# A change to a kernel

A Trainium2 kernel in raw Bass. Each change is traced through the code before it is run; then its result is given, and at the end why.

## The inputs

From the reference program:

~~~python
D_MODEL = 1024
BATCH = 1
SEQ = 256
DEPTH = 2
CHUNK = 64
N_MIXERS = 2
N_A = (DEPTH + 1) // 2
N_B = DEPTH // 2
NORM_EPS = 1e-6
MLA_HEADS = 8
QK_NOPE = 128
QK_ROPE = 64
QK_HEAD = QK_NOPE + QK_ROPE
V_HEAD = 128
Q_LORA = 384
KV_LORA = 256
ROPE_BASE = 10000.0
Q_BLOCK = 128
LRU_WIDTH = D_MODEL
LRU_HEADS = 8
LRU_BLOCK = LRU_WIDTH // LRU_HEADS
CONV_WIDTH = 4
LRU_C = 8.0
DENSE_FF = 2816
N_EXPERTS = 8
TOP_K = 2
EXPERT_FF = 3584
MAX_POS_OFFSET = 8192
kernel_name = "hybrid_mla_rglru_moe_stream_encoder"
~~~

The reference program's inputs, by name, type and shape:

~~~text
x: float32 [1, 256, 1024]
positions: int32 [1, 256]
norm_mix: float32 [2, 1024]
norm_ffn: float32 [2, 1024]
mla_w_in: float32 [1, 1024, 704]
mla_g_qa: float32 [1, 384]
mla_w_qb: float32 [1, 384, 1536]
mla_g_kva: float32 [1, 256]
mla_w_kvb: float32 [1, 256, 2048]
mla_g_qn: float32 [1, 192]
mla_g_kn: float32 [1, 192]
mla_w_o: float32 [1, 1024, 1024]
lru_w_in: float32 [1, 1024, 2048]
lru_b_in: float32 [1, 2048]
lru_conv_w: float32 [1, 4, 1024]
lru_conv_b: float32 [1, 1024]
lru_w_gate_a: float32 [1, 8, 128, 128]
lru_b_gate_a: float32 [1, 8, 128]
lru_w_gate_i: float32 [1, 8, 128, 128]
lru_b_gate_i: float32 [1, 8, 128]
lru_lambda: float32 [1, 1024]
lru_w_out: float32 [1, 1024, 1024]
lru_b_out: float32 [1, 1024]
ffn_w1: float32 [1, 1024, 2816]
ffn_w3: float32 [1, 1024, 2816]
ffn_w2: float32 [1, 2816, 1024]
moe_w_router: float32 [1, 1024, 8]
moe_b_router: float32 [1, 8]
moe_w1: float32 [1, 8, 1024, 3584]
moe_w3: float32 [1, 8, 1024, 3584]
moe_w2: float32 [1, 8, 3584, 1024]
~~~

## The kernel

This version passes the check below. Parts that the changes do not touch are left out, as marked.

~~~python
from contextlib import ExitStack
import numpy as np
import concourse.bass as bass
from concourse import mybir
ALU = mybir.AluOpType
ACT = mybir.ActivationFunctionType
AX = mybir.AxisListType
F32 = mybir.dt.float32
F32R = mybir.dt.float32r
I32 = mybir.dt.int32
U32 = mybir.dt.uint32
P = 128
BANK = 512
SBUF_BASE, SBUF_END = 16512, 229344
NORM_EPS = 1e-6
ROPE_BASE = 10000.0
# ... lines 17 to 23 stand in the diff
TWO_PI_B = round((2 * np.pi - TWO_PI_A) * 2 ** 21) / 2 ** 21
TWO_PI_C = float(2 * np.pi - TWO_PI_A - TWO_PI_B)
ROUND_MAGIC = 12582912.0
PI_FLOOR = 3.1415925
class Region:
    def __init__(self, nc, base, size):
        self.nc, self.base, self.at, self.end = nc, base, base, base + size
    def take(self, name, shape, dtype=F32):
        size = 4 * int(np.prod(shape[1:]))
        tensor = self.nc.alloc_sbuf_tensor_at(name, shape, dtype, offset=self.at)
        self.at += (size + 31) // 32 * 32
        assert self.at <= self.end, (name, self.at, self.end)
        return tensor
    def skip(self, size):
        part = Region(self.nc, self.at, size)
        self.at += size
        assert self.at <= self.end
        return part
class Chain:
    def __init__(self, engine, sem):
        self.engine, self.sem, self.count = engine, sem, 0
# ... lines 45 to 52 left out
def encoder_trunk(nc, x, positions, norm_mix, norm_ffn, mla_w_in, mla_g_qa, mla_w_qb, mla_g_kva,
# ... lines 54 to 69 left out
    KQ, KKV = Q_LORA // P, KV_LORA // P
    FF = ffn_w1.shape[2]
    LRU_HEADS, E = lru_w_gate_a.shape[1], moe_w1.shape[1]
    EFF = moe_w1.shape[3]
    assert (TT, KD, HEADS, NOPE, ROPE, V_HEAD, E, LRU_HEADS) == (2, 8, 8, 128, 64, 128, 8, 8)
# ... lines 75 to 82 left out
    U_KV = [add((0, rows_of(w_kvb, 0, KKV, slice(i * 1024, (i + 1) * 1024)))) for i in range(2)]
    U_Q = [add((0, rows_of(w_qb, 0, KQ, slice(i * BANK, (i + 1) * BANK)))) for i in range(3)]
    U_WO = [add((0, rows_of(w_o, 2 * i, 2))) for i in range(4)]
    N_ATT = len(units)
    FSTEPS = FF // 256
    assert FF == 256 * FSTEPS
    U_F1, U_F3, U_F2 = {}, {}, {}
    for s in range(FSTEPS + 1):
        cols = slice(s * 256, (s + 1) * 256)
        if s < FSTEPS:
            U_F1[s] = add((0, rows_of(ffn_w1[0], 0, KD, cols)))
        if s:
            U_F2[s - 1] = add((0, rows_of(ffn_w2[0], 2 * (s - 1), 2)))
        if s < FSTEPS:
# ... lines 97 to 107 left out
    U_X, U_G, U_GA, U_O = {}, {}, {}, {}
    for kind, s in lru_steps:
        if kind == "X":
            U_X[s] = add((0, rows_of(lru_w_in[0], 0, KD, slice(D + s * 256, D + (s + 1) * 256))))
        elif kind == "G":
            U_G[s] = add((0, rows_of(lru_w_in[0], 0, KD, slice(s * 256, (s + 1) * 256))))
        elif kind == "O":
            U_O[s] = add((0, rows_of(lru_w_out[0], 2 * s, 2)))
        else:
            U_GA[s] = add((0, lru_w_gate_a[0, 2 * s:2 * s + 2].rearrange("h i j -> i h j")),
                          (256, lru_w_gate_i[0, 2 * s:2 * s + 2].rearrange("h i j -> i h j")))
    N_PRE = len(units)
    width = [max(c + p.shape[1] * p.shape[2] for c, p in u) for u in units]
    MSTEPS = EFF // BANK
    assert EFF == MSTEPS * BANK
    M_W1, M_W3, M_W2 = {}, {}, {}
    body_units = []
    for t in range(MSTEPS + 1):
        if t < MSTEPS:
            for name, table in (("w1", M_W1), ("w3", M_W3)):
                for half in range(2):
                    table[t, half] = len(body_units)
                    body_units.append((name, t, half))
        if t:
            for half in range(2):
# ... lines 133 to 148 stand in the diff
    sbuf = Region(nc, SBUF_BASE, SBUF_END - SBUF_BASE)
    res = sbuf.take("residual", [P, TT, D])
    act_hi = sbuf.take("act_hi", [P, KD * SEQ], F32R)
# ... lines 152 to 161 stand in the diff
    cols = sbuf.take("vector_cols", [P, P])
    ones = sbuf.take("ones", [P, P])
    before = sbuf.take("before", [P, P])
    slot_ids = sbuf.take("slot_ids", [P, 2 * P])
    expert_ids = sbuf.take("expert_ids", [P, E])
    w_router = sbuf.take("w_router", [P, KD, E])
    b_router = sbuf.take("b_router", [P, E])
    sumsq = sbuf.take("sumsq", [P, 8])
    rstd = sbuf.take("rstd", [P, 8])
    minus_half = sbuf.take("minus_half", [P, 16])
    rank = sbuf.take("rank", [P, TT, E])
    gates = sbuf.take("gates", [P, TT, E])
    counts = sbuf.take("counts", [P, E], I32)
    slot_gate = sbuf.take("slot_gate", [P, 1])
    decay = sbuf.take("decay", [P, 2, LRU_HEADS])
    def over(base, size):
        return Region(nc, base, size)
    m = over(mid.base, 18432)
    trig = [m.take(f"trig{i}", [P, TT, HALF]) for i in range(4)]
    m = over(mid.base + 8192, 18432 - 8192)
    xn = m.take("x_normed", [P, TT, D])
    m = over(mid.base, 18432)
# ... lines 184 to 186 left out
    junk = over(mid.base + 8192, 8192).take("squares", [P, UNIT])
    m = over(mid.base, 18432)
# ... lines 189 to 191 left out
    m = over(mid.base, 18432)
# ... lines 193 to 208 left out
    m = over(mid.base, 18432)
# ... lines 210 to 213 left out
    m = over(mid.base, 18432)
# ... lines 215 to 225 left out
    far = over(raw_region.base + ATT_SLOTS * UNIT * 4, (RAW_SLOTS - ATT_SLOTS) * UNIT * 4)
# ... lines 227 to 236 left out
    act_junk = over(qT_at, 8192).take("act_squares", [P, UNIT])
# ... lines 238 to 272 left out
    with ctx:
        ps = ctx.enter_context(nc.psum_tensor("ps", [P, 8, BANK], F32))
        def sem(name):
            return ctx.enter_context(nc.semaphore(name))
        raw_landed = [sem(f"raw_landed{i}") for i in range(RAW_SLOTS)]
        hi_ready = sem("hi_ready")
        lo_ready = sem("lo_ready")
        unit_used = sem("unit_used")
# ... lines 281 to 296 left out
        lat_rstd, lat_turned = sem("lat_rstd"), sem("lat_turned")
        lat_hi_ready, lat_lo_ready = sem("lat_hi_ready"), sem("lat_lo_ready")
        kv0_copied, kv1_copied, q_copied = sem("kv0_copied"), sem("kv1_copied"), sem("q_copied")
# ... lines 300 to 333 left out
        def experts(engine, body, prologue=None, last=None, extra=None):
# ... lines 335 to 343 left out
            with engine.Fori(0, E) as e:
                n_tokens = engine.value_load(counts[0:1, bass.ds(e, 1)], min_val=0, max_val=SEQ)
                with engine.If(n_tokens > P):
                    (extra or body)(engine.snap(done, min_val=E, max_val=2 * E), e, P)
                    engine.reg_add(done, done, 1)
            return engine.snap(done, min_val=E, max_val=2 * E)
        def held(engine, value):
            return value if isinstance(value, int) else engine.snap(value)
        def y_parts(s):
            if s < LSTEPS - 2:
                return ly_hi[:], ly_lo[:]
# ... lines 355 to 387 stand in the diff
                    sp.dma_start(dst, src).then_inc(raw_landed[slot_of(g)], 16)
            def body(n, e, off):
                base = sp.snap(n * N_BODY)
                w1, w3, w2 = (w[0, bass.ds(e, 1)] for w in (moe_w1, moe_w3, moe_w2))
                for u, (name, t, half) in enumerate(body_units):
                    if name == "w2":
                        r0 = t * BANK + half * 256
                        src = w2[:, r0:r0 + 256, :].rearrange("o (k p) n -> p (o k) n", p=P)
                    else:
                        w = w1 if name == "w1" else w3
                        src = w[:, half * 512:half * 512 + 512, t * BANK:(t + 1) * BANK]
# ... lines 399 to 405 stand in the diff
                sp.wait_ge(res_ready, sp.snap(done * 4 + (R_PRE + 2 * (i + 1))))
                sp.dma_start(out[0, i * P:(i + 1) * P, :], res[:, i, :]).then_inc(out_sem, 16)
            sp.wait_ge(out_sem, 16 * TT)
        @block.gpsimd
        def _(pool):
            own = Chain(pool, pool_own)
            def power(dst, src, n, scale, bias, done):
# ... lines 413 to 420 left out
            pool.affine_select(out=ident[:], in_=ident[:], compare_op=ALU.not_equal, fill=1.0,
                               base=0, pattern=[[-1, P]], channel_multiplier=1).then_inc(const_ready, 1)
# ... lines 423 to 438 left out
            own.step(pool.affine_select(out=before[:], in_=before[:], compare_op=ALU.is_gt, fill=0.0,
                                        base=0, pattern=[[1, P]], channel_multiplier=-1))
            own.step(pool.memset(mask[0:P // 2, P // 2:P], NEG))
            own.step(pool.iota(slot_ids[:], pattern=[[1, 2 * P]], base=0, channel_multiplier=0,
                               allow_small_or_imprecise_dtypes=True))
            own.step(pool.iota(expert_ids[:], pattern=[[1, E]], base=0, channel_multiplier=0,
# ... lines 445 to 457 left out
            own.settle()
            power(rsh[:, 0, :], ssh[:, 0, :], 16, 1.0 / QK_HEAD, NORM_EPS, head_rstd)
            pool.wait_ge(head_sq_act, 16)
            pool.wait_ge(head_sq, TT + 16)
            power(rsh[:, 1, :], ssh[:, 1, :], 16, 1.0, QK_HEAD * NORM_EPS, head_rstd)
            for i in range(1, 4):
                norm(i)
# ... lines 465 to 471 stand in the diff
                pe.matmul(dst, a[0], b[0], start=start, stop=False)
                pe.matmul(dst, a[0], b[1], start=False, stop=False)
                return pe.matmul(dst, a[1], b[0], start=False, stop=stop)
            def parts(pair, *index):
                return tuple(t[index] for t in pair)
            acts = (act_hi, act_lo)
            def token_block(k, i):
# ... lines 479 to 483 left out
            def use(g):
                pe.wait_ge(lo_ready, g + 1)
# ... lines 486 to 503 left out
            for j, g in enumerate(U_WIN):
# ... lines 505 to 513 left out
                ins.then_inc(unit_used, 1)
# ... lines 515 to 525 left out
            for j, g in enumerate(U_KV):
# ... lines 527 to 535 left out
                ins.then_inc(unit_used, 1)
            for j, g in enumerate(U_Q):
# ... lines 538 to 544 left out
                ins.then_inc(unit_used, 1)
# ... lines 546 to 548 left out
            for b in range(12):
# ... lines 550 to 553 left out
                elif b >= 8:
# ... lines 555 to 557 left out
                for kk in range(2):
                    for i in range(TT):
                        if b < 4:
                            src = qn[:, i, 2 * b + kk, 0:NOPE]
                        elif b < 8:
                            src = kn[:, i, 2 * (b - 4) + kk, :]
                        elif b < 10:
# ... lines 565 to 608 left out
            def into_residual(g, chunk_parts, first, last):
                use(g)
                if last:
                    for i in range(TT):
                        for c in range(2):
# ... lines 614 to 616 left out
                            ins.then_inc(unit_used if (i, c) == (TT - 1, 1) else sum_ready, 1)
# ... lines 618 to 624 left out
                ins.then_inc(unit_used, 1)
# ... lines 626 to 629 left out
            def ffn_up(g, s, which):
# ... lines 631 to 637 left out
                ins.then_inc(unit_used, 1)
            def ffn_down(s):
# ... lines 640 to 642 left out
                into_residual(U_F2[s], lambda kk, i: (f_hi[:, kk * SEQ + i * P:kk * SEQ + (i + 1) * P],
                                                      f_lo[:, kk * SEQ + i * P:kk * SEQ + (i + 1) * P]),
                              s == 0, s == FSTEPS - 1)
            for s in range(FSTEPS + 1):
                if s < FSTEPS:
# ... lines 648 to 651 left out
                    ffn_up(U_F1[s], s, 0)
                if s:
                    ffn_down(s - 1)
                if s < FSTEPS:
                    ffn_up(U_F3[s], s, 1)
            turn_norm(2)
            def lru_in(g, s, bank):
                use(g)
                for c in range(2):
                    for k in range(KD):
                        if g == U_X[0] and c == 0:
# ... lines 663 to 665 left out
                ins.then_inc(unit_used, 1)
# ... lines 667 to 672 left out
            def lru_gates(s):
                use(U_GA[s])
                pe.wait_ge(xc_lo_ready, s + 1)
                for a in range(2):
                    for c in range(2):
                        ins = product(ps[:, 6 + a, c * SEQ:(c + 1) * SEQ], cols_of(U_GA[s], a * 256 + c * P, P),
                                      (lc_hi[:, c, :], lc_lo[:, c, :]), True, True)
                ins.then_inc(unit_used, 1)
# ... lines 681 to 693 left out
            for kind, s in lru_steps:
                if kind == "X":
# ... lines 696 to 699 left out
                    lru_in(U_X[s], s, 4)
                elif kind == "G":
                    if s:
                        pe.wait_ge(gate_ready, 2 * s)
                    lru_in(U_G[s], s, 5)
                elif kind == "GA":
# ... lines 706 to 734 left out
            def gather(base):
                pe.wait_ge(sel_ready, base + 2)
# ... lines 737 to 744 left out
            def scatter(base, number):
                pe.wait_ge(selT_ready, number)
                for i in range(TT):
                    for b in range(2):
                        pe.wait_ge(y_lo_split, base + (b + 1))
# ... lines 750 to 753 left out
            def one_pass(n, e, kind):
                u_base, t_base = held(pe, n * N_BODY), held(pe, n * MSTEPS)
                h_base, s_base = held(pe, n * 2), held(pe, n * 4)
                selT_count = held(pe, n + 1)
                def split(u):
                    pe.wait_ge(lo_ready, u_base + (N_PRE + u + 1))
                def up(table, t, half, bank):
                    u = table[t, half]
                    split(u)
                    for k in range(4):
                        kk = 4 * half + k
                        ins = product(ps[:, bank, :], (in_hi[:, kk * P:(kk + 1) * P], in_lo[:, kk * P:(kk + 1) * P]),
                                      cols_of(N_PRE + u, k * BANK, BANK), kk == 0, kk == KD - 1)
                    ins.then_inc(unit_used, 1)
# ... lines 768 to 772 left out
                def down(t):
                    pe.wait_ge(hT_lo_ready, t_base + (t + 1))
                    for half in range(2):
                        u = M_W2[t, half]
                        split(u)
                        for k in range(2):
                            c = 2 * half + k
                            for b in range(2):
                                ins = product(ps[:, 4 + b, :], (hT_hi[:, c * P:(c + 1) * P], hT_lo[:, c * P:(c + 1) * P]),
                                              cols_of(N_PRE + u, k * D + b * BANK, BANK),
                                              t == 0 and c == 0, t == MSTEPS - 1 and c == 3)
                        ins.then_inc(unit_used, 1)
                if kind == "extra":
                    pe.wait_ge(res_ready, s_base + (R_PRE + 4))
                    gather(h_base)
                for t in range(MSTEPS):
# ... lines 789 to 791 left out
                    elif t == 1 and kind != "extra":
                        pe.wait_ge(res_ready, s_base + (R_PRE + 2))
                    up(M_W1, t, 0, bank)
                    if t == 0:
                        pe.wait_ge(in_lo_ready, h_base + 2)
                    up(M_W1, t, 1, bank)
                    if t == 0 and kind != "extra":
# ... lines 799 to 808 left out
                    up(M_W3, t, 0, bank + 1)
                    up(M_W3, t, 1, bank + 1)
                    if t == 1 and kind != "extra":
# ... lines 812 to 815 left out
                if kind == "next":
                    gather(h_base + 2)
                down(MSTEPS - 1)
                if kind != "next":
                    scatter(h_base + 2, selT_count + 1)
            def first_tokens():
                pe.wait_ge(y_zeroed, 1)
                gather(0)
            experts(pe, lambda n, e, off: one_pass(n, e, "next"), first_tokens,
# ... lines 825 to 835 stand in the diff
                    act.wait_ge(x_landed, 16 * TT)
                else:
                    act.wait_ge(res_ready, 4 * i - 2)
                act.activation(xn[:, 0, :], res[:, 0, :], ACT.Square, accum_out=sumsq[:, 0:1]).then_inc(sq_act, 1)
            def norm_apply(i):
                act.wait_ge(rstd_ready, i + 1)
                act.activation(xn[:, 0, :], res[:, 0, :], ACT.Copy, scale=rstd[:, 0:1]).then_inc(xn0_ready, 1)
            def norm_hi(i, gain):
                for k in range(KD):
                    act.wait_ge(xn_turned, 4 * i + k // 2 + 1)
                    act.activation(act_hi[:, k * SEQ:(k + 1) * SEQ], ps[:, 4 + k // 2, k % 2 * SEQ:(k % 2 + 1) * SEQ],
                                   ACT.Copy, scale=cols[:, gain + k:gain + k + 1]).then_inc(act_hi_ready, 1)
# ... lines 848 to 850 left out
            for g in range(6):
                hi(g)
            act.wait_ge(unit_used, U_WIN[-1] + 1)
            for i in range(TT):
                act.wait_ge(rstd_ready, 1)
                for c in range(2):
                    w = CAT // 2
                    act.activation(hcat[:, i, c * w:(c + 1) * w], ps[:, 2 * i + c, 0:w], ACT.Copy,
                                   scale=rstd[:, i:i + 1]).then_inc(cat_ready, 1)
            hi(6)
            act.wait_ge(cols_ready, 3)
            for c in range(LAT):
                act.wait_ge(lat_turned, min(c // 2 * 2 + 2, LAT))
                act.activation(lat_hi[:, c, :], ps[:, 4 + c // 2, c % 2 * SEQ:(c % 2 + 1) * SEQ], ACT.Copy,
                               scale=cols[:, R_QA + c:R_QA + c + 1]).then_inc(lat_hi_ready, 1)
            act.wait_ge(cat_ready, 2 * TT)
            for i in range(TT):
                cat_junk = act_junk[:, i * 1024:(i + 1) * 1024]
                act.activation(cat_junk[:, 0:Q_LORA], hcat[:, i, 0:Q_LORA], ACT.Square,
                               accum_out=sumsq[:, 2 + i:3 + i]).then_inc(cat_sq, 1)
                act.activation(cat_junk[:, Q_LORA:Q_LORA + KV_LORA], hcat[:, i, Q_LORA:Q_LORA + KV_LORA], ACT.Square,
                               accum_out=sumsq[:, 4 + i:5 + i]).then_inc(cat_sq, 1)
            act.activation(sin[:], trig[2][:], ACT.Sin).then_inc(trig_ready, 1)
            act.activation(cos[:], trig[3][:], ACT.Sin).then_inc(trig_ready, 1)
            hi(7)
            def copy_kv(j):
                for c in range(2):
                    src = ps[:, 4 * j + c, :].rearrange("p (h d) -> p h d", h=2)
                    h = 4 * j + 2 * c
                    act.activation(kn[:, 0, h:h + 2, :], src[:, :, 0:NOPE], ACT.Copy,
                                   scale=rstd[:, 4:5]).then_inc(kv0_copied, 1)
                    act.activation(vt[:, 0, h:h + 2, :], src[:, :, NOPE:], ACT.Copy,
                                   scale=rstd[:, 4:5]).then_inc(kv0_copied, 1)
            def head_squares(which, src, width, squares):
                for h in range(HEADS):
                    act.activation(squares[:, h * width:(h + 1) * width], src[:, 0, h, :], ACT.Square,
                                   accum_out=ssh[:, which, h:h + 1]).then_inc(head_sq_act, 1)
            act.wait_ge(lat_rstd, 1)
            copy_kv(0)
            hi(8)
            copy_kv(1)
            act.wait_ge(kv0_copied, 8)
            act.wait_ge(cat_sq, 4)
            head_squares(0, kn, NOPE, act_junk)
            for j in range(3):
                hi(9 + j)
                for i in range(TT):
                    q_flat = qn[:, i, :, :].rearrange("p h d -> p (h d)")
                    act.activation(q_flat[:, j * BANK:(j + 1) * BANK], ps[:, 2 * j + i, :], ACT.Copy,
                                   scale=rstd[:, 2 + i:3 + i]).then_inc(q_copied, 1)
            act.wait_ge(head_rstd, 1)
            for h in range(HEADS):
                act.activation(kn[:, 0, h, :], kn[:, 0, h, :], ACT.Copy, scale=rsh[:, 0, h:h + 1]).then_inc(kn0_scaled, 1)
            act.wait_ge(q_copied, 6)
            head_squares(1, qn, QK_HEAD, q_junk)
            act.wait_ge(const_ready, 2)
            for b in range(0, 12, 2):
# ... lines 908 to 910 left out
                if b < 4:
                    act.activation(qT[:, 2 * b:2 * b + 2, :], src, ACT.Copy,
                                   scale=cols[:, R_QN:R_QN + 1]).then_inc(kqT_act, 1)
                elif b < 8:
                    act.activation(kT[:, 2 * (b - 4):2 * (b - 4) + 2, :], src, ACT.Copy,
                                   scale=cols[:, R_KN:R_KN + 1]).then_inc(kqT_act, 1)
                elif b < 10:
                    act.activation(krT[:, 2 * (b - 8):2 * (b - 8) + 2, :], src, ACT.Copy).then_inc(kqT_act, 1)
                else:
                    h = 4 * (b - 10)
                    act.activation(qrT[0:ROPE, h:h + 4:2, :], src[0:ROPE], ACT.Copy).then_inc(kqT_act, 1)
                    act.activation(qrT[ROPE:P, h + 1:h + 4:2, :], src[ROPE:P], ACT.Copy).then_inc(kqT_act, 1)
# ... lines 923 to 931 left out
            def probs_T(h):
# ... lines 933 to 935 left out
                act.activation(prT[h % 2][:], ps[:, 4 + h % 2, 0:3 * P], ACT.Copy).then_inc(probsT_ready, 1)
            def head_hi(h):
                act.wait_ge(pv_ready, h + 1)
                act.activation(act_hi[:, h * SEQ:(h + 1) * SEQ], ps[:, 6 + h % 2, 0:SEQ],
                               ACT.Copy).then_inc(o_hi_ready, 1)
            for h in range(HEADS + 3):
                if h < HEADS:
                    exps(h)
                if 2 <= h < HEADS + 2:
# ... lines 945 to 955 stand in the diff
                act.wait_ge(unit_used, U_F1[s] + 1)
                act.activation(f_h[s % 2][:], ps[:, b, :], ACT.Silu).then_inc(f_silu, 1)
# ... lines 958 to 975 stand in the diff
            def x_work(s):
                act.wait_ge(unit_used, U_X[s] + 1)
                if s:
                    act.wait_ge(conv_ready, 2 * s)
                for c in range(2):
                    b = R_BIN + KD + 2 * s + c
                    act.activation(xpad[:, c, 3:3 + SEQ], ps[:, 4, c * SEQ:(c + 1) * SEQ], ACT.Identity,
# ... lines 983 to 985 left out
            def conv_hi(s):
                act.wait_ge(conv_ready, 2 * (s + 1))
                act.activation(lc_hi[:], xc[:], ACT.Copy).then_inc(xc_hi_ready, 1)
            def g_work(s):
                if s:
                    act.wait_ge(y_ready, s)
                act.wait_ge(unit_used, U_G[s] + 1)
# ... lines 993 to 996 left out
            def a_work(s):
                act.wait_ge(unit_used, U_GA[s] + 1)
# ... lines 999 to 1005 left out
                                       bias=cols[:, b:b + 1]).then_inc(sig_ready, 1)
                act.wait_ge(sig_ready, 4 * s + 2)
                for c in range(2):
                    h = 2 * s + c
                    act.activation(tm[:, c, :], ra[:, c, :], ACT.Tanh, scale=decay[:, 0, h:h + 1]).then_inc(at_ready, 1)
                for c in range(2):
# ... lines 1012 to 1018 stand in the diff
                act.wait_ge(y_ready, s + 1)
                if s == LSTEPS - 2:
# ... lines 1021 to 1027 stand in the diff
            act.wait_ge(sq_dve, 4)
            for b in range(KD // 2):
                act.wait_ge(rx_turned, b + 1)
                act.activation(rxT[:, 2 * b:2 * b + 2, :], ps[:, b, :].rearrange("p (k t) -> p k t", k=2),
                               ACT.Copy).then_inc(rxT_ready, 1)
            for i in range(TT):
                act.wait_ge(rx_ready, 2 * (i + 1))
# ... lines 1035 to 1041 stand in the diff
                    act.wait_ge(gathered, base + (b + 1))
                    act.activation(in_hi[:, b * BANK:(b + 1) * BANK], ps[:, 2 + b, :], ACT.Copy).then_inc(in_hi_ready, 1)
            def hi_of(u_base, l_base, u):
# ... lines 1045 to 1052 stand in the diff
                def silu(t):
                    act.wait_ge(unit_used, u_base + (N_PRE + M_W1[t, 1] + 1))
                    if t == 0 and kind != "extra":
                        act.wait_ge(scattered, n * 4 + 4)
                    act.activation(e_h[t % 2][:], ps[:, 2 * (t % 2), :], ACT.Silu).then_inc(silu_ready, 1)
                def turned(t):
                    act.wait_ge(h_turned, t_base + (t + 1))
                    act.activation(hT_hi[:], ps[:, 6, :], ACT.Copy).then_inc(hT_hi_ready, 1)
# ... lines 1061 to 1072 stand in the diff
                            if t == 1:
                                act.wait_ge(selT_turned, n + 1)
                                act.activation(selT[:], ps[:, 7, 0:SEQ], ACT.Copy).then_inc(selT_ready, 1)
# ... lines 1076 to 1083 stand in the diff
                for b in range(2):
                    act.activation(y_hi[:, b * BANK:(b + 1) * BANK], ps[:, 4 + b, :], ACT.Copy,
                                   scale=slot_gate[:, 0:1]).then_inc(out_hi_ready, 1)
            def first_tokens():
                act.activation(selT[:], slot_ids[:], ACT.Copy, scale=0.0).then_inc(selT_ready, 1)
                take_in(0)
            experts(act, lambda n, e, off: one_pass(n, "next"), first_tokens,
                    lambda n, e, off: one_pass(n, "last"), lambda n, e, off: one_pass(n, "extra"))
# ... lines 1092 to 1101 stand in the diff
                    dve.wait_ge(x_landed, 16 * TT)
                else:
                    dve.wait_ge(res_ready, 4 * i)
                dve.tensor_tensor_reduce(xn[:, 1, :], res[:, 1, :], res[:, 1, :], 1.0, 0.0, ALU.mult, ALU.add,
                                         sumsq[:, 1:2]).then_inc(sq_dve, 1)
            def norm_apply(i):
                dve.wait_ge(rstd_ready, i + 1)
# ... lines 1109 to 1120 left out
            for g in range(3):
                lo(g)
# ... lines 1123 to 1138 left out
            for g in range(3, 6):
                lo(g)
# ... lines 1141 to 1148 left out
            lo(6)
# ... lines 1150 to 1174 left out
            lo(7)
            def copy_kv(j):
                dve.wait_ge(unit_used, U_KV[j] + 1)
# ... lines 1178 to 1186 left out
            lo(8)
            copy_kv(1)
            lo(9)
# ... lines 1190 to 1194 left out
            lo(10)
            lo(11)
# ... lines 1197 to 1212 left out
            for b in range(1, 12, 2):
# ... lines 1214 to 1225 left out
                elif b < 8:
                    dve.tensor_scalar(kT[:, 2 * (b - 4):2 * (b - 4) + 2, :], src, cols[:, R_KN:R_KN + 1], None,
                                      ALU.mult).then_inc(kqT_dve, 1)
                elif b < 10:
# ... lines 1230 to 1260 left out
                    head_lo(h - 3)
            def add_residual(last_unit, n):
                for i in range(TT):
                    for c in range(2):
                        if (i, c) == (TT - 1, 1):
                            dve.wait_ge(unit_used, last_unit + 1)
                        else:
# ... lines 1268 to 1281 stand in the diff
                dve.wait_ge(unit_used, U_F3[s] + 1)
                dve.wait_ge(f_silu, s + 1)
# ... lines 1284 to 1292 stand in the diff
                dve.tensor_scalar(w_router[:, k, :], w_router[:, k, :], cols[:, r:r + 1], None,
                                  ALU.mult).then_inc(w_gained, 1)
            absl, z, d, w, w2, acc = lam
            lam_cols = cols[:, R_LAM:R_LAM + LRU_HEADS]
            own.link(dve.tensor_scalar(d[:], lam_cols, -1.0, None, ALU.mult))
            dve.tensor_tensor(absl[:], lam_cols, d[:], ALU.min).then_inc(lam_ready, 1)
            dve.wait_ge(lam_exp, 1)
# ... lines 1300 to 1303 left out
            own.link(dve.memset(acc[:], 2.0 / 19))
            for k in range(17, 0, -2):
                own.link(dve.tensor_tensor(acc[:], acc[:], w2[:], ALU.mult))
                own.link(dve.tensor_scalar(acc[:], acc[:], 2.0 / k, None, ALU.add))
            own.link(dve.tensor_tensor(acc[:], acc[:], w[:], ALU.mult))
            own.link(dve.tensor_scalar(d[:], cols[:, R_LAM:R_LAM + LRU_HEADS], 0.0, None, ALU.min))
            own.link(dve.tensor_tensor(d[:], d[:], acc[:], ALU.subtract))
# ... lines 1311 to 1326 stand in the diff
                    conv(0)
                    conv_lo(0)
            def conv(s):
                dve.wait_ge(xb_ready, 2 * (s + 1))
                for c in range(2):
                    h = 2 * s + c
                    def tap(j):
# ... lines 1334 to 1348 left out
            def a_work(s):
                dve.wait_ge(sig_ready, 4 * (s + 1))
                own.link(dve.tensor_tensor(iu[:], iu[:], xc[:], ALU.mult))
                if s + 1 < LSTEPS:
                    conv(s + 1)
                dve.wait_ge(at_ready, 4 * s + 4)
                own.link(dve.tensor_tensor(a_squared[:], ra[:], ra[:], ALU.mult))
                dve.scalar_tensor_tensor(out=tm[:], in0=a_squared[:], scalar=1.0, in1=tm[:], op0=ALU.add,
                                         op1=ALU.mult).then_inc(v_ready, 1)
# ... lines 1358 to 1364 stand in the diff
                    own.step(dve.tensor_tensor_scan(iu[:, c, :], ra[:, c, :], iu[:, c, :], 0.0, ALU.mult, ALU.add))
                own.settle()
                dve.wait_ge(gate_ready, 2 * (s + 1))
                dve.tensor_tensor(iu[:], iu[:], gate[:], ALU.mult).then_inc(y_ready, 1)
                dve.wait_ge(y_hi_ready, s + 1)
# ... lines 1370 to 1376 stand in the diff
            dve.wait_ge(rstd_ready, 4)
            dve.wait_ge(gain_rows, 1)
            for i in range(TT):
                for c in range(2):
                    at = slice(c * BANK, (c + 1) * BANK)
                    dve.scalar_tensor_tensor(out=rx[:, i, at], in0=res[:, i, at], scalar=rstd[:, i:i + 1],
                                             in1=ps[:, 4 + c, :], op0=ALU.mult, op1=ALU.mult).then_inc(rx_ready, 1)
# ... lines 1384 to 1423 left out
                    dve.tensor_scalar(sel[:, i, :], slot_ids[:, off:off + P], rank[:, i, bass.ds(e, 1)], None,
                                      ALU.is_equal).then_inc(sel_ready, 1)
            def take_in(base):
                for b in range(2):
                    dve.wait_ge(in_hi_ready, base + (b + 1))
                    at = slice(b * BANK, (b + 1) * BANK)
                    dve.tensor_tensor(in_lo[:, at], ps[:, 2 + b, :], in_hi[:, at].bitcast(F32),
# ... lines 1431 to 1438 stand in the diff
                    for b in range(2):
                        dve.wait_ge(scattered, base + (2 * i + b + 1))
                        at = slice(b * BANK, (b + 1) * BANK)
                        dve.tensor_tensor(res[:, i, at], res[:, i, at], ps[:, 2 + 2 * i + b, :],
                                          ALU.add).then_inc(res_ready, 1)
            def one_pass(n, e, off, kind):
                u_base, t_base = held(dve, n * N_BODY), held(dve, n * MSTEPS)
                h_base, s_base = held(dve, n * 2), held(dve, n * 4)
                def mult(t):
                    dve.wait_ge(unit_used, u_base + (N_PRE + M_W3[t, 1] + 1))
                    dve.wait_ge(silu_ready, t_base + (t + 1))
                    dve.tensor_tensor(e_h[t % 2][:], e_h[t % 2][:], ps[:, 2 * (t % 2) + 1, :],
                                      ALU.mult).then_inc(h_ready, 1)
                def turned(t):
                    dve.wait_ge(hT_hi_ready, t_base + (t + 1))
                    dve.tensor_tensor(hT_lo[:], ps[:, 6, :], hT_hi[:].bitcast(F32), ALU.subtract).then_inc(hT_lo_ready, 1)
                if kind == "extra":
# ... lines 1456 to 1480 stand in the diff
                    at = slice(b * BANK, (b + 1) * BANK)
                    dve.scalar_tensor_tensor(out=y_lo[:, at], in0=ps[:, 4 + b, :], scalar=slot_gate[:, 0:1],
                                             in1=y_hi[:, at].bitcast(F32), op0=ALU.mult,
                                             op1=ALU.subtract).then_inc(y_lo_split, 1)
                if kind != "next":
                    dve.wait_ge(res_ready, s_base + (R_PRE + 4))
                    add_scattered(s_base + 4)
# ... lines 1488 to 1494 stand in the diff
                    lambda n, e, off: one_pass(n, e, off, "last"), lambda n, e, off: one_pass(n, e, off, "extra"))
_INS = ["x", "positions", "norm_mix", "norm_ffn", "mla_w_in", "mla_g_qa", "mla_w_qb", "mla_g_kva", "mla_w_kvb",
        "mla_g_qn", "mla_g_kn", "mla_w_o", "lru_w_in", "lru_b_in", "lru_conv_w", "lru_conv_b", "lru_w_gate_a",
        "lru_b_gate_a", "lru_w_gate_i", "lru_b_gate_i", "lru_lambda", "lru_w_out", "lru_b_out", "ffn_w1",
        "ffn_w3", "ffn_w2", "moe_w_router", "moe_b_router", "moe_w1", "moe_w3", "moe_w2"]
def kernel(**inputs):
    import numpy as _np
# ... lines 1502 to 1509 left out
    args = [nc.dram_tensor(name, a.shape, _mybir.dt.from_np(a.dtype), kind="ExternalInput").ap()
            for name, a in arrays.items()]
    shape = inputs["x"].shape
    args.append(nc.dram_tensor("out_dram", shape, _mybir.dt.float32, kind="ExternalOutput").ap())
    encoder_trunk(nc, *args)
    return _run(nc, [arrays], core_ids=[0]).results[0]["out_dram"]
~~~

## The check

Each version is built for the chip and then run in the instruction-level simulator with its race detector on. The run must end, and the outputs must be finite and agree with the reference within bounds. A version can fail by a data race, a semaphore race, a deadlock, NaN or inf, wrong values, a read of memory that it has not written, or a refusal by the build. The simulator fills memory that was never written with NaN and refuses most reads of bytes that still belong to an earlier tile. The race detector takes semaphore waits and drains, with what follows from them, as order. Queue order serves between TensorE's matmuls and transposes, except in the row-tile case below; on another engine it does not order a compute instruction's write after an earlier compute instruction's read, whatever the distance. It also counts as data races, when nothing orders them, two engines on one PSUM bank and 32-partition quadrant, reads included; two matmuls from different row tiles of one tiling mode into one bank and quadrant; and two Pool instructions in which different Q7 cores both read or both write the same 16 partitions, the cores being counted from each operand's start partition. A wait on an engine's compute instruction covers its earlier compute instructions. Most reads of SBUF or PSUM bytes last written under another tensor's name are refused, padding included.

## Change 1, to the kernel above

~~~diff
--- before.py
+++ after.py
@@ -17,7 +17,8 @@
 UNIT = 2048
 RAW_SLOTS = 14
 ATT_SLOTS = 5
-SPLIT_SLOTS = 3
+HI_SLOTS = 6
+AHEAD = 5
 NEG = -1.0e30
 MISS = 1000.0
 TWO_PI_A = 6.28125
@@ -133,16 +134,18 @@
                 M_W2[t - 1, half] = len(body_units)
                 body_units.append(("w2", t - 1, half))
     N_BODY = len(body_units)
-    assert N_BODY % RAW_SLOTS == 0 and N_BODY % SPLIT_SLOTS == 0
+    assert N_BODY % RAW_SLOTS == 0 and N_BODY % HI_SLOTS == 0 and AHEAD < HI_SLOTS
     OCC = N_BODY // RAW_SLOTS
-    order = [(N_ATT + i) % ATT_SLOTS for i in range(ATT_SLOTS)] + list(range(ATT_SLOTS, RAW_SLOTS))
+    order = ([N_ATT % ATT_SLOTS] + list(range(ATT_SLOTS, RAW_SLOTS))
+             + [(N_ATT + i) % ATT_SLOTS for i in range(1, ATT_SLOTS)])
+    FAR_SLOTS = RAW_SLOTS - ATT_SLOTS
     def slot_of(g):
         return g % ATT_SLOTS if g < N_ATT else order[(g - N_ATT) % RAW_SLOTS]
     landed_at, count = [], [0] * RAW_SLOTS
     for g, parts in enumerate(units):
         count[slot_of(g)] += 16 * len(parts)
         landed_at.append(count[slot_of(g)])
-    for g in range(N_PRE, N_PRE + SPLIT_SLOTS):
+    for g in range(N_PRE, N_PRE + AHEAD):
         landed_at.append(count[slot_of(g)] + 16)
         width.append(UNIT)
     slot_count = list(count)
@@ -152,10 +155,11 @@
     act_lo = sbuf.take("act_lo", [P, KD * SEQ], F32R)
     mid = sbuf.skip(18432)
     raw_region = sbuf.skip(RAW_SLOTS * UNIT * 4)
-    w_hi = [sbuf.take(f"w_hi{i}", [P, UNIT], F32R) for i in range(SPLIT_SLOTS)]
-    w_lo = [sbuf.take(f"w_lo{i}", [P, UNIT], F32R) for i in range(SPLIT_SLOTS)]
+    w_hi = [sbuf.take(f"w_hi{i}", [P, UNIT], F32R) for i in range(HI_SLOTS)]
     raw = [Region(nc, raw_region.base + i * UNIT * 4, UNIT * 4).take(f"w_raw{i}", [P, UNIT])
            for i in range(RAW_SLOTS)]
+    w_lo = [Region(nc, raw_region.base + i * UNIT * 4, UNIT * 4).take(f"w_lo{i}", [P, UNIT], F32R)
+            for i in range(RAW_SLOTS)]
     ident = sbuf.take("ident", [P, P])
     rows = sbuf.take("vector_rows", [P, P])
     lam = [sbuf.take(f"lam{i}", [P, LRU_HEADS]) for i in range(6)]
@@ -355,33 +359,31 @@
             at = (s - LSTEPS + 2) * 2 * SEQ
             return tuple(t[:, at:at + 2 * SEQ].rearrange("p (c t) -> p c t", c=2) for t in (act_hi, act_lo))
         def lru_order(split, x_work, g_work, a_work):
-            split(U_X[0] + 2)
+            split(U_X[0] + AHEAD - 1)
             for i, (kind, s) in enumerate(lru_steps[:-2]):
                 g = U_X[0] + i
                 if kind == "GA":
                     a_work(s)
                 else:
-                    split(g + SPLIT_SLOTS)
+                    split(g + AHEAD)
                 if kind == "X":
                     x_work(s)
                 elif kind == "G" and g_work:
                     g_work(s)
-            split(N_PRE + 1)
+            split(N_PRE + AHEAD - 2)
         @block.sync
         def _(sp):
             sp.dma_start(rows[0:R_FFN, :], vectors[0][1]).then_inc(mix_landed, 16)
             for i in range(TT):
                 sp.dma_start(res[:, i, :], x[0, i * P:(i + 1) * P, :]).then_inc(x_landed, 16)
             for g, parts in enumerate(units):
-                if g < N_ATT:
+                if g <= N_ATT:
                     if g >= ATT_SLOTS:
-                        sp.wait_ge(lo_ready, g - ATT_SLOTS + 1)
-                elif g < N_ATT + ATT_SLOTS:
-                    sp.wait_ge(lo_ready, g - ATT_SLOTS + 1)
-                elif g < N_ATT + RAW_SLOTS:
+                        sp.wait_ge(unit_used, g - ATT_SLOTS + 1)
+                elif g <= N_ATT + FAR_SLOTS:
                     sp.wait_ge(pv_ready, HEADS)
                 else:
-                    sp.wait_ge(lo_ready, g - RAW_SLOTS + 1)
+                    sp.wait_ge(unit_used, g - RAW_SLOTS + 1)
                 for c0, src in parts:
                     n, w = src.shape[1], src.shape[2]
                     dst = raw[slot_of(g)][:, c0:c0 + n * w].rearrange("p (k n) -> p k n", k=n)
@@ -399,7 +401,7 @@
                         src = src.rearrange("o (k p) n -> p (o k) n", p=P)
                     slot = slot_of(N_PRE + u)
                     dst = raw[slot][:, :].rearrange("p (k n) -> p k n", k=src.shape[1])
-                    sp.wait_ge(lo_ready, base + (N_PRE + u - RAW_SLOTS + 1))
+                    sp.wait_ge(unit_used, base + (N_PRE + u - RAW_SLOTS + 1))
                     sp.dma_start(dst, src).then_inc(raw_landed[slot], 16)
             done = experts(sp, body)
             for i in range(TT):
@@ -465,7 +467,7 @@
             pool.wait_ge(routed, 1)
             pool.memset(y_hi[:].bitcast(F32), 0.0).then_inc(y_zeroed, 1)
         def split_ap(g):
-            return w_hi[g % SPLIT_SLOTS], w_lo[g % SPLIT_SLOTS]
+            return w_hi[g % HI_SLOTS], w_lo[slot_of(g)]
         @block.tensor
         def _(pe):
             def product(dst, a, b, start, stop):
@@ -825,11 +827,14 @@
                     lambda n, e, off: one_pass(n, e, "last"), lambda n, e, off: one_pass(n, e, "extra"))
         @block.scalar
         def _(act):
+            split = [0]
             def hi(g):
+                assert g == split[0], (g, split)
+                split[0] += 1
                 act.wait_ge(raw_landed[slot_of(g)], landed_at[g])
-                if g >= SPLIT_SLOTS:
-                    act.wait_ge(unit_used, g - SPLIT_SLOTS + 1)
-                act.activation(w_hi[g % SPLIT_SLOTS][:, 0:width[g]], raw[slot_of(g)][:, 0:width[g]],
+                if g >= HI_SLOTS:
+                    act.wait_ge(unit_used, g - HI_SLOTS + 1)
+                act.activation(w_hi[g % HI_SLOTS][:, 0:width[g]], raw[slot_of(g)][:, 0:width[g]],
                                ACT.Copy).then_inc(hi_ready, 1)
             def norm_squares(i):
                 if i == 0:
@@ -945,11 +950,11 @@
                     probs_T(h - 2)
                 if h >= 3:
                     head_hi(h - 3)
-            for g in range(12, 15):
+            for g in range(12, 17):
                 hi(g)
             norm_squares(1)
             norm_apply(1)
-            hi(15)
+            hi(17)
             norm_hi(1, R_FFN)
             def f_gate(s):
                 b = 4 + 2 * (s % 2)
@@ -958,18 +963,18 @@
             def f_split(s):
                 act.wait_ge(f_h_ready, s + 1)
                 act.activation(f_hi[:], f_h[s % 2][:], ACT.Copy).then_inc(f_hi_ready, 1)
-            hi(N_ATT + 3)
+            hi(N_ATT + AHEAD)
             f_gate(0)
-            hi(N_ATT + 4)
+            hi(N_ATT + AHEAD + 1)
             f_split(0)
             act.wait_ge(lam_ready, 1)
             act.activation(lam[1][:], lam[0][:], ACT.Exp).then_inc(lam_exp, 1)
             for s in range(1, FSTEPS):
-                hi(U_F1[s] + 3)
+                hi(U_F1[s] + AHEAD)
                 f_gate(s)
-                hi(U_F1[s] + 4)
+                hi(U_F1[s] + AHEAD + 1)
                 f_split(s)
-                hi(U_F1[s] + 5)
+                hi(U_F1[s] + AHEAD + 2)
             norm_squares(2)
             norm_apply(2)
             norm_hi(2, R_MIX + KD)
@@ -1012,7 +1017,7 @@
                     h = 2 * s + c
                     act.activation(ra[:, c, :], ra[:, c, :], ACT.Exp, scale=decay[:, 1, h:h + 1]).then_inc(at_ready, 1)
                 if s + 1 < LSTEPS:
-                    hi(U_GA[s] + SPLIT_SLOTS)
+                    hi(U_GA[s] + AHEAD)
                     conv_hi(s + 1)
                 act.wait_ge(v_ready, s + 1)
                 act.activation(tm[:], tm[:], ACT.Sqrt).then_inc(mult_ready, 1)
@@ -1021,7 +1026,7 @@
                     act.wait_ge(unit_used, U_G[LSTEPS - 1] + 1)
                 act.activation(y_parts(s)[0], iu[:], ACT.Copy).then_inc(y_hi_ready, 1)
                 if s + 1 == LSTEPS:
-                    hi(U_GA[s] + SPLIT_SLOTS)
+                    hi(U_GA[s] + AHEAD)
             lru_order(hi, x_work, g_work, a_work)
             norm_squares(3)
             act.wait_ge(sq_act, 4)
@@ -1035,7 +1040,7 @@
                 act.activation(act_hi[:, i * D:(i + 1) * D], rx[:, i, :], ACT.Copy).then_inc(tok_hi_ready, 1)
             act.wait_ge(top_ready, 1)
             act.activation(rsm[3][:, :, 0:1], rsm[2][:, :, 0:1], ACT.Exp).then_inc(top_exp, 1)
-            hi(N_PRE + 2)
+            hi(N_PRE + AHEAD - 1)
             act.wait_ge(routed, 1)
             def take_in(base):
                 for b in range(2):
@@ -1045,8 +1050,8 @@
                 slot = slot_of(N_PRE + u)
                 landed = slot_count[slot] + 16 * (u // RAW_SLOTS + 1)
                 act.wait_ge(raw_landed[slot], l_base + landed)
-                act.wait_ge(unit_used, u_base + (N_PRE + u - SPLIT_SLOTS + 1))
-                act.activation(w_hi[(N_PRE + u) % SPLIT_SLOTS][:], raw[slot][:], ACT.Copy).then_inc(hi_ready, 1)
+                act.wait_ge(unit_used, u_base + (N_PRE + u - HI_SLOTS + 1))
+                act.activation(w_hi[(N_PRE + u) % HI_SLOTS][:], raw[slot][:], ACT.Copy).then_inc(hi_ready, 1)
             def one_pass(n, kind):
                 u_base, t_base = held(act, n * N_BODY), held(act, n * MSTEPS)
                 h_base, l_base = held(act, n * 2), held(act, n * (16 * OCC))
@@ -1061,12 +1066,12 @@
                 if kind == "extra":
                     hi_of(u_base, l_base, 0)
                     take_in(h_base)
-                    hi_of(u_base, l_base, 1)
-                    hi_of(u_base, l_base, 2)
-                for u in range(3, N_BODY):
+                    for u in range(1, AHEAD):
+                        hi_of(u_base, l_base, u)
+                for u in range(AHEAD, N_BODY):
                     hi_of(u_base, l_base, u)
                     for t in range(MSTEPS):
-                        if u == M_W1[t, 1] + 3:
+                        if u == M_W1[t, 1] + AHEAD:
                             silu(t)
                             if t:
                                 turned(t - 1)
@@ -1076,8 +1081,9 @@
                                 act.activation(slot_gate[:], ps[:, 7, SEQ:SEQ + 1], ACT.Copy).then_inc(gate_col_ready, 1)
                 turned(MSTEPS - 1)
                 if kind == "next":
+                    hi_of(u_base, l_base, N_BODY)
                     take_in(h_base + 2)
-                    for u in range(3):
+                    for u in range(1, AHEAD):
                         hi_of(u_base, l_base, N_BODY + u)
                 act.wait_ge(unit_used, u_base + (N_PRE + N_BODY))
                 act.wait_ge(gate_col_ready, n + 1)
@@ -1092,10 +1098,13 @@
         @block.vector
         def _(dve):
             own = Chain(dve, dve_own)
+            split = [0]
             def lo(g):
+                assert g == split[0], (g, split)
+                split[0] += 1
                 dve.wait_ge(hi_ready, g + 1)
-                s, w = g % SPLIT_SLOTS, width[g]
-                dve.tensor_tensor(w_lo[s][:, 0:w], raw[slot_of(g)][:, 0:w], w_hi[s][:, 0:w].bitcast(F32),
+                s, h, w = slot_of(g), g % HI_SLOTS, width[g]
+                dve.tensor_tensor(w_lo[s][:, 0:w], raw[s][:, 0:w], w_hi[h][:, 0:w].bitcast(F32),
                                   ALU.subtract).then_inc(lo_ready, 1)
             def norm_scale(i):
                 if i == 0:
@@ -1268,14 +1277,13 @@
                             dve.wait_ge(sum_ready, 3 * n + 2 * i + c + 1)
                         at = slice(c * BANK, (c + 1) * BANK)
                         dve.tensor_tensor(res[:, i, at], res[:, i, at], ps[:, 2 * i + c, :], ALU.add).then_inc(res_ready, 1)
-            for g in range(12, 14):
+            for g in range(12, 17):
                 lo(g)
             add_residual(U_WO[-1], 0)
             norm_scale(1)
             norm_apply(1)
             norm_lo(1, R_FFN)
-            lo(14)
-            lo(15)
+            lo(17)
             def f_mult(s):
                 b = 4 + 2 * (s % 2)
                 h = f_h[s % 2][:]
@@ -1284,9 +1292,9 @@
                 dve.tensor_tensor(h, h, ps[:, b + 1, :], ALU.mult).then_inc(f_h_ready, 1)
                 dve.wait_ge(f_hi_ready, s + 1)
                 dve.tensor_tensor(f_lo[:], f_h[s % 2][:], f_hi[:].bitcast(F32), ALU.subtract).then_inc(f_lo_ready, 1)
-            lo(N_ATT + 3)
+            lo(N_ATT + AHEAD)
             f_mult(0)
-            lo(N_ATT + 4)
+            lo(N_ATT + AHEAD + 1)
             dve.wait_ge(small_landed, 32)
             for k in range(KD):
                 r = R_FFN + KD + k
@@ -1311,16 +1319,16 @@
             own.step(dve.tensor_scalar(decay[:, 0, :], d[:], -8.0, None, ALU.mult))
             own.link(dve.tensor_scalar(decay[:, 1, :], d[:], 8.0, None, ALU.mult))
             for s in range(1, FSTEPS):
-                lo(U_F1[s] + 3)
-                lo(U_F1[s] + 4)
+                lo(U_F1[s] + AHEAD)
+                lo(U_F1[s] + AHEAD + 1)
                 f_mult(s)
                 if s < FSTEPS - 1:
-                    lo(U_F1[s] + 5)
+                    lo(U_F1[s] + AHEAD + 2)
             add_residual(U_F2[FSTEPS - 1], 1)
             norm_scale(2)
             norm_apply(2)
             norm_lo(2, R_MIX + KD)
-            lo(U_G[0])
+            lo(U_F1[FSTEPS - 1] + AHEAD + 2)
             own.link(dve.memset(xpad[:, :, 0:3], 0.0))
             def x_work(s):
                 if s == 0:
@@ -1358,7 +1366,7 @@
                 if s + 1 < LSTEPS:
                     dve.wait_ge(v_ready, s + 1)
                     conv_lo(s + 1)
-                    lo(U_GA[s] + SPLIT_SLOTS)
+                    lo(U_GA[s] + AHEAD)
                 dve.wait_ge(mult_ready, s + 1)
                 own.link(dve.tensor_tensor(iu[:], iu[:], tm[:], ALU.mult))
                 for c in range(2):
@@ -1370,7 +1378,7 @@
                 y_hi_part, y_lo_part = y_parts(s)
                 dve.tensor_tensor(y_lo_part, iu[:], y_hi_part.bitcast(F32), ALU.subtract).then_inc(y_lo_ready, 1)
                 if s + 1 == LSTEPS:
-                    lo(U_GA[s] + SPLIT_SLOTS)
+                    lo(U_GA[s] + AHEAD)
             lru_order(lo, x_work, None, a_work)
             add_residual(U_O[LSTEPS - 1], 2)
             norm_scale(3)
@@ -1431,8 +1439,8 @@
                                       ALU.subtract).then_inc(in_lo_ready, 1)
             def lo_of(u_base, u):
                 dve.wait_ge(hi_ready, u_base + (N_PRE + u + 1))
-                s = (N_PRE + u) % SPLIT_SLOTS
-                dve.tensor_tensor(w_lo[s][:], raw[slot_of(N_PRE + u)][:], w_hi[s][:].bitcast(F32),
+                s, h = slot_of(N_PRE + u), (N_PRE + u) % HI_SLOTS
+                dve.tensor_tensor(w_lo[s][:], raw[s][:], w_hi[h][:].bitcast(F32),
                                   ALU.subtract).then_inc(lo_ready, 1)
             def add_scattered(base):
                 for i in range(TT):
@@ -1456,25 +1464,26 @@
                     select(e, off)
                     lo_of(u_base, 0)
                     take_in(h_base)
-                    lo_of(u_base, 1)
-                    lo_of(u_base, 2)
-                for u in range(3, N_BODY):
+                    for u in range(1, AHEAD):
+                        lo_of(u_base, u)
+                for u in range(AHEAD, N_BODY):
                     lo_of(u_base, u)
-                    if u == M_W1[0, 1] + 3 and kind != "extra":
+                    if u == M_W1[0, 1] + AHEAD and kind != "extra":
                         dve.wait_ge(res_ready, s_base + R_PRE)
                         add_scattered(s_base)
-                    if u == M_W1[2, 1] + 3 and kind == "next":
+                    if u == M_W1[2, 1] + AHEAD and kind == "next":
                         dve.wait_ge(selT_turned, n + 1)
                         select(e + 1, 0)
                     for t in range(MSTEPS):
-                        if t and u == M_W1[t, 1] + 3:
+                        if t and u == M_W1[t, 1] + AHEAD:
                             turned(t - 1)
-                        if u == M_W3[t, 1] + 2:
+                        if u == M_W3[t, 1] + AHEAD - 1:
                             mult(t)
                 turned(MSTEPS - 1)
                 if kind == "next":
+                    lo_of(u_base, N_BODY)
                     take_in(h_base + 2)
-                    for u in range(3):
+                    for u in range(1, AHEAD):
                         lo_of(u_base, N_BODY + u)
                 for b in range(2):
                     dve.wait_ge(out_hi_ready, h_base + (b + 1))
@@ -1488,7 +1497,7 @@
             def first_tokens():
                 dve.wait_ge(routed, 1)
                 select(0, 0)
-                lo(N_PRE + 2)
+                lo(N_PRE + AHEAD - 1)
                 take_in(0)
                 dve.memset(y_lo[:].bitcast(F32), 0.0).then_inc(y_lo_split, 2)
             experts(dve, lambda n, e, off: one_pass(n, e, off, "next"), first_tokens,
~~~

### Trace

1. The diff in order:
- Constants: `SPLIT_SLOTS = 3` becomes `HI_SLOTS = 6`, `AHEAD = 5`.
- `order`: slot `N_ATT % 5` first, then slots 5..13, then the other four near slots. `landed_at` gains 5 entries.
- SBUF: 3 `w_hi` plus 3 `w_lo` become 6 `w_hi`. The 14 `w_lo` now lie on the bytes of `raw[i]`.
- `lru_order`: offsets move from 3 to 5.
- SP: the waits on `lo_ready` become waits on `unit_used`, in the prologue and in the body.
- `split_ap`: indexes `w_hi` modulo 6, `w_lo` by slot.
- ACT: `hi` waits `unit_used >= g - 5` from g = 6 on (before: `g - 2` from g = 3 on). The FFN, LRU and MoE call positions shift.
- DVE: `lo` writes `w_lo[slot]` in place over `raw[slot]`. Its calls shift, and `take_in` follows the first next-expert split.

2. Space. Before, 6 tensors of 8192 B were taken after the raw region. Now 6 are taken, and the overlaid `w_lo` takes nothing. The total is unchanged.

3. Unit numbers. `CAT` is 384 + 256 + 64 = 704. A pair of k rows is 1408 columns, which fits UNIT, so `w_in` needs 4 units (0..3). Then `U_KV` = 4, 5, `U_Q` = 6, 7, 8, `U_WO` = 9..12 and `N_ATT` = 13. The old sequence `hi(15)` then `hi(N_ATT + 3)` = 16 agrees, and so does the new `hi(17)` then `hi(N_ATT + 5)` = 18.

4. Is the raw/`w_lo` overlay read under a wrong name? DMA writes `raw[s]`. ACT reads `raw[s]` in `hi`. DVE waits `hi_ready >= g+1`, then reads `raw[s]` and writes `w_lo[s]` in one elementwise instruction at equal addresses and width `w`. PE waits `lo_ready` in `use` and reads `w_lo`. The next DMA waits `unit_used`. An fp32 `tensor_tensor` has no 2-port mode, so no second half is overwritten early. The name order is raw, `w_lo`, raw; closed for full-width units.

5. Slot reuse. g = 13 uses slot 3, whose last user is g = 8; SP waits `unit_used >= 9`, right. g = 14..22 use slots 5..13 behind `pv_ready >= 8`. g = 23 uses slot (13+1)%5 = 4, last user g = 9, wait 23-14+1 = 10. g = 24 uses slot 0, user g = 10, wait 11. g = 26 uses slot 2, user g = 12, wait 13. g = 27 returns to slot 3, user 13, wait 14. All match.

6. `w_hi` reuse. g waits `unit_used >= g-5`, so unit g-6 is done. MSTEPS is 7, so N_BODY = 4*7 + 2*7 = 42, divisible by 14 and 6. Slot numbers repeat per pass. Closed.

7. The relaxed wait in `hi`: did anything else on ACT lean on it? Old `hi(g)` gave `unit_used >= g - 2`. ACT queue around attention, as printed:
   - `hi(7)`, later `act.wait_ge(lat_rstd, 1)`, `copy_kv(0)`
   - `hi(8)`, `copy_kv(1)`
   - `hi(9 + j)`, then activations reading `ps[:, 2 * j + i, :]`.

   ACT's `copy_kv` is printed whole and holds no wait at all. DVE's version begins with `dve.wait_ge(unit_used, U_KV[j] + 1)`. The q loop on ACT is also printed whole, with no wait apart from those inside `hi`.

8. Old numbers: `hi(7)` waited 5 = U_KV[0]+1. `hi(8)` waited 6 = U_KV[1]+1. `hi(9)`, `hi(10)`, `hi(11)` waited 7, 8, 9 = U_Q[j]+1. So that wait was exactly what ordered these PSUM reads after the matmuls.

9. New numbers: `hi(7)` waits `unit_used >= 2`, `hi(8)` waits 3, `hi(9..11)` wait 4, 5, 6. Is there a stronger order through the landing? SP issues unit g after `unit_used >= g - 4`, so `raw_landed` implies 3 for g = 7, 4 for g = 8, and 5, 6, 7 for g = 9..11. ACT's explicit `unit_used >= U_WIN[-1] + 1` gives 4. `copy_kv(0)` needs 5 and has 4. `copy_kv(1)` needs 6 and has 4. The q copies need 7, 8, 9 and have 5, 6, 7. Every one is short.

10. Can another semaphore on ACT's path stand for the KV matmuls? `lat_turned` is signalled by the PE transposes of the latent, which supply the KV operands and come before those products. `cat_ready` and `cat_sq` are ACT's own. `lat_rstd` names the latent norm, which by its printed inputs comes from the squares in `sumsq[:, 2..5]`; its Pool lines are left out, and nothing printed ties it to units 4 or 5. `trig` serves the sine work. `head_rstd` is waited only after the q copies. Nothing printed supplies the order.

11. What is in those banks? `copy_kv(0)` on ACT reads `ps[:, 0]` and `ps[:, 1]`, which PE fills with unit 4's product. Earlier those banks held the `w_in` result that `hcat` was copied from. The ACT read and the PE writes of one bank and quadrant are unordered. The Trainium skill's PSUM page says two engines there at once raise `PSUM_COLLISION`, and that the chip does not arbitrate. On a chip with a late PE the values are stale as well.

12. Does a deadlock come earlier? `hi(12)`..`hi(16)` ask for at most `unit_used >= 11`, that is WO units 9 and 10. Those need only head results, already issued by ACT and DVE, and `lo(9)`, `lo(10)`, issued before. `hi(17)` asks for 12. In the FFN, `hi(18)` asks for 13 and `hi(19)` for 14, which `f_gate(0)` has waited for. At s = 1 (`U_F1[1]` = 15), `hi(20)` needs 15, `hi(21)` 16 and `hi(22)` 17, all units whose splits are queued earlier. No cycle there.

13. MoE, briefly: `hi_of(N_BODY)` before `take_in` needs `unit_used` of unit 36 of this pass, which PE reaches before `gather`. `landed` is 16*(42//14+1) = 64 above the base, the fourth landing. No fault found there.

14. Weighing: the attention copies on ACT lost the only wait that placed them after the KV and Q matmuls. This holds whatever the timing, since the detector takes only semaphores as order across engines. The forecast is a data race on PSUM at `copy_kv(0)`, with the q copies exposed the same way. Wrong values would be a later consequence.

Verdict before the run: it fails with a data race (chance of passing: 4 in 100).

### Result

The version failed with a data race.

~~~text
PsumBankConflict: PSUM bank conflict (core 0): Activation READ(ps) and the earlier PE WRITE(ps) both use PSUM bank 0, partitions 0-31, and nothing orders them: the earlier instruction is PE instruction #131 and engine Activation is only synchronized with PE instructions through #125.
Prior Instruction I-1147 :  PE Matmult out=[dt.float32@ps_set:[[4096, 128], [1, 512]]] in=[dt.float32r@w_hi4_56_set+1024:[[2048, 128], [1, 512]], dt.float32r@latent_lo_161_set+1024:[[1280, 128], [1, 128]]] start_tensor_calc=False stop_tensor_calc=True tile_size=(128, 128) tile_position=(0, 0) 
Current Instruction I-5913 : ACT Activation wait:S[lat_rstd]>=1 out=[dt.float32@k_nope_163_set:[[2048, 128], [1, 256]]] in=[dt.float32@ps_set:[[4096, 128], [256, 2], [1, 128]], 0, dt.float32@rstd_102_set+4:[[8, 128], [1, 1]], 0] func=ActivationFunctionType.Copy  update:S[kv0_copied]++1
~~~

## Trying a fix

Step 9 found it: the message's Activation, waiting `lat_rstd` and writing `k_nope` from bank 0, is `copy_kv(0)`; the PE Matmult, #131 against #125 ordered, reads `w_hi4`, unit 4. Explicit `unit_used` waits must replace the lost ones, likewise in `copy_kv(1)` and the q copies.

~~~diff
--- before.py
+++ after.py
@@ -880,4 +880,5 @@
             hi(7)
             def copy_kv(j):
+                act.wait_ge(unit_used, U_KV[j] + 1)
                 for c in range(2):
                     src = ps[:, 4 * j + c, :].rearrange("p (h d) -> p h d", h=2)
@@ -900,4 +901,5 @@
             for j in range(3):
                 hi(9 + j)
+                act.wait_ge(unit_used, U_Q[j] + 1)
                 for i in range(TT):
                     q_flat = qn[:, i, :, :].rearrange("p h d -> p (h d)")
~~~

The copies again wait for counts 5, 6, 7, 8 and 9, the numbers the old `hi` gave at the same places. The splits of those units are queued earlier, so no cycle arises, and no space or count changes. Later FFN, LRU and expert reads on ACT name their own waits. The remaining risk is a left-out line that leaned on the earlier split positions or on the old SP waits; a pass is likelier than not. Chance of passing: 77 in 100.

The patched version passed the check.

The run confirms both waits together; neither hunk was tested alone, the q copies' race was never reported by itself, and the patched version was not run on a chip. It cures the fault: each copy waits for its unit's last matmul, not more. It gives up some read-ahead: `hi(8)` to `hi(11)` queue behind those waits on ACT. The printed lines show no further place to mend.

## Why change 1 failed

The rule is the check's: two engines on one PSUM bank and 32-partition quadrant need an order, reads included. Before the change, the reuse wait in `hi`, `g - SPLIT_SLOTS + 1`, gave it, since its counts equalled those that the copies need. On a chip the Trainium skill's PSUM page adds that colliding reads mostly return wrong data; an early read could also take stale contents.

The trace in hindsight. Steps 7 to 9 decided it: the split's reuse wait was also the copies' only order after the matmuls. Step 10 rested on left-out Pool lines for `lat_rstd`; the message settles that doubt, since with that wait ACT is still ordered short of the writer. Step 3's unit numbers are supported by `w_hi4` in the message. The second fault named, the q copies, follows from the same arithmetic but no run reported it; the patched version closes it with `U_Q[j] + 1`. The verdicts on the overlay, slots and deadlock fit the patched version, which keeps those lines and passed.

To carry over. When a change loosens a reuse wait, as by deepening a buffer, list the later instructions on that engine, and on engines ordered only through it, that touch other memory which the awaited engine reads or writes, and recompute whether any remaining wait still gives the order they need.
